# A change to a kernel

A Trainium2 kernel in raw Bass. Each change is traced through the code before it is run; then its result is given, and at the end why.

## The inputs

From the reference program:

~~~python
D_MODEL = 1024
BATCH = 1
SEQ = 256
DEPTH = 2
N_HEADS = 16
HEAD_DIM = D_MODEL // N_HEADS
N_KV_HEADS = 4
GROUP = N_HEADS // N_KV_HEADS
ROT_DIM = HEAD_DIM // 4
ROPE_THETA = 500000.0
WINDOW = 128
BLOCK = 128
CONV_WIDTH = D_MODEL
CONV_K = 3
D_FF = -(-8 * D_MODEL // (3 * 256)) * 256
Q_W = N_HEADS * HEAD_DIM
KV_W = N_KV_HEADS * HEAD_DIM
IN_COLS = Q_W + 2 * KV_W + 3 * CONV_WIDTH + 2 * D_MODEL
RMS_EPS = 1e-6
NEG_INF = -1e30
CHUNK = 64
N_A_LAYERS = DEPTH // 2
N_B_LAYERS = DEPTH - N_A_LAYERS
EPS = 1e-6
MA_HEADS = 8
MA_QK = 64
MA_V = D_MODEL // MA_HEADS
MA_CONV = 4
MA_QK_COLS = 2 * MA_HEADS * MA_QK
MA_PROJ = MA_QK_COLS + 2 * D_MODEL + 2 * MA_HEADS
SB_HEADS = 16
SB_DIM = D_MODEL // SB_HEADS
SB_BLOCK = 128
PEER_HEADS = 8
PEER_NKEYS = 128
PEER_EXPERTS = PEER_NKEYS * PEER_NKEYS
PEER_QDIM = 256
PEER_TOPK = 16
PEER_BLOCK = 128
_drawn_inputs = setup_inputs
def setup_inputs(seed=0):
    out = dict(first_inputs(seed))
    for name, value in second_inputs(seed + 1).items():
        if name != "x":
            out[name + "_2"] = value
    return out
def setup_inputs(seed=0):
    import zlib
    import numpy as np
    out = dict(_drawn_inputs(seed))
    spreads = {}
    factors = {'attn_sink': 8.0,
     'ada_b_2': 8.0,
     'norm_mix_g_2': 8.0,
     'norm_ffn_g_2': 8.0,
     'ma_hnorm_g_2': 8.0,
     'kv_ada_b_2': 8.0,
     'kv_norm_g_2': 8.0,
     'k_norm_g_2': 8.0,
     'sb_q_norm_g_2': 8.0}
    for name, (base, spread) in spreads.items():
        noise = np.random.default_rng([zlib.crc32(name.encode()), seed]).standard_normal(out[name].shape)
        drawn = base * np.exp(spread * noise) if base else spread * noise
        out[name] = __import__('jax').numpy.asarray(drawn.astype(out[name].dtype))
    for name, factor in factors.items():
        out[name] = (out[name] * factor).astype(out[name].dtype)
    return out
~~~

## The kernel

This version passes the check below. Parts that the changes do not touch are left out, as marked.

~~~python
import math
from contextlib import ExitStack
import numpy as np
import concourse.bass as bass
from concourse import mybir
F32 = mybir.dt.float32
F32R = mybir.dt.float32r
I32 = mybir.dt.int32
U32 = mybir.dt.uint32
ALU = mybir.AluOpType
ACT = mybir.ActivationFunctionType
AX = mybir.AxisListType
P = 128
D = 1024
SEQ = 256
NT = SEQ // P
KC = D // P
DEPTH = 2
# ... lines 19 to 25 left out
FC = D_FF // P
EPS = 1e-6
NEG = -1e30
R = 4
# ... lines 30 to 37 left out
ROOTS = "abs_reciprocal_sqrt_and_small"
D_UNITS = 4 + 4 + 4 + 4 + 4 + FC
A_UNITS = 4 + 2 + 4 + 6 + 4 + 4 + 4 + 4
G_PRE, G_FFN, CONVW = 0, KC, 2 * KC
NCOL = 2 * KC + 3 * KC
LSTM_HEADS, LSTM_QK, LSTM_V, LSTM_CONV = 8, 64, 128, 4
SB_HEADS, SB_DIM = 16, 64
PEER_HEADS, NKEYS, TOPK = 8, 128, 16
# ... lines 46 to 49 left out
PICKS = PEER_HEADS * TOPK
RING = 8
HALF_RING = RING // 2
# ... lines 53 to 59 stand in the diff
    for name, n in steps:
# ... lines 61 to 66 stand in the diff
    return [(("core", i), CORE) for i in range(len(STICK_GROUPS[t]) + 2)]
def plan_of(t):
    out, q, step = ((3, 3, 4), (2, 2, 3))[t]
# ... lines 70 to 75 stand in the diff
N_MIX, N_FFN, N_KV, LCONV = 0, 2 * KC, 4 * KC, 5 * KC
NCOL2 = 5 * KC + LSTM_CONV * KC
PEER_A_UNITS = 4 + 8 + 8 + 2
LSTM_A_UNITS = 6 + 8 + LSTM_HEADS + 4
TILE_A_UNITS = 10 + 2 + 2 + 2 + 4 + 4
SLOTS_B, R2, SLOTS_T = 16, 2, 12
# ... lines 82 to 88 stand in the diff
def build(nc, ins, out):
    ctx = ExitStack()
    with ctx:
        def sem(name):
            return ctx.enter_context(nc.semaphore(name))
        def psum(name):
            return ctx.enter_context(nc.psum_tensor(name, [P, 512], F32))
        def sb(name, shape, dt=F32, stack=ctx):
# ... lines 97 to 100 left out
        xn = sb("xn", [P, NT, D], F32, normed)
        normed.close()
        flo_b = sb("flo_b", [P, KC, SEQ], F32R)
        hT = sb("hT", [P, KC, SEQ])
# ... lines 105 to 109 left out
        rsb = sb("rsb", [P, 32])
        modA = sb("modA", [P, 5, KC])
        cols = sb("cols", [P, NCOL])
        ssx = sb("ssx", [P, NT])
        rsx = sb("rsx", [P, NT])
# ... lines 115 to 117 left out
        junk = sb("junk", [P, D])
        rsv, rsa = sb("rsv", [P, 32]), sb("rsa", [P, 32])
        first = ExitStack()
        def sa(name, shape, dt=F32):
# ... lines 122 to 130 left out
        def st(name, shape, dt=F32):
# ... lines 132 to 141 left out
        S = st("S", [P, 2, NT, SEQ])
# ... lines 143 to 161 left out
        grows = sb("grows", [P, 3, D])
        lstm = ExitStack()
        def sl(name, shape, dt=F32):
            return sb(name, shape, dt, lstm)
# ... lines 166 to 172 stand in the diff
        vaug = sl("vaug", [P, NT, LSTM_HEADS, LSTM_V + 1])
        so = sl("so", [P, NT, D])
        numS = sl("numS", [P, LSTM_HEADS, NT, LSTM_V + 1])
# ... lines 176 to 180 left out
        dcol = sl("dcol", [P, LSTM_HEADS, NT])
        rcol = sl("rcol", [P, LSTM_HEADS * NT])
        lstm.close()
        def se(name, shape, dt=F32):
            return sb(name, shape, dt)
        keysT = se("keysT", [P, 2, NKEYS])
# ... lines 187 to 189 left out
        sc = se("sc", [P, 2 * PEER_HEADS, NKEYS])
# ... lines 191 to 198 left out
        eidx = se("eidx", [P, NT, PICKS], I32)
# ... lines 200 to 203 left out
        ring_a = wring[:, R2:R].rearrange("p r k n -> p (r k n)").rearrange("p (r d) -> p r d", d=2 * D)
        ring_b = se("ring_b", [P, HALF_RING, 2 * D])
# ... lines 206 to 212 stand in the diff
        early.close()
        qpt = cand[:, :, :].rearrange("p h (a n) -> p (h a) n", a=2)
        def sk(name, shape, dt=F32):
            return sb(name, shape, dt)
        after = sk("after", [P, P])
# ... lines 218 to 228 left out
        pd = [psum("pd0"), psum("pd1")]
# ... lines 230 to 233 left out
        w_free = sem("w_free")
# ... lines 235 to 238 left out
        pd_full, pd_free = sem("pd_full"), sem("pd_free")
        pa_full, pa_free = sem("pa_full"), sem("pa_free")
# ... lines 241 to 266 left out
        cols2_in, lstm_in, stick_in, experts_in = sem("cols2_in"), sem("lstm_in"), sem("stick_in"), sem("experts_in")
        mod_ready = sem("mod_ready")
        grows_ready = sem("grows_ready")
        v_ready = sem("v_ready")
        qk_pre, qk_silu = sem("qk_pre"), sem("qk_silu")
        if_full, if_abs, if_log, if_sum, if_exp = sem("if_full"), sem("if_abs"), sem("if_log"), sem("if_sum"), sem("if_exp")
# ... lines 273 to 279 stand in the diff
        spm_ready, cum_full, cum_read = sem("spm_ready"), sem("cum_full"), sem("cum_read")
        ex_ready, a_exp, a_used = sem("ex_ready"), sem("a_exp"), sem("a_used")
        qp_ready, sc_ready, chosen = sem("qp_ready"), sem("sc_ready"), sem("chosen")
        g_arg, g_exp = sem("g_arg"), sem("g_exp")
        rows_free, wait_seen = sem("rows_free"), sem("wait_seen")
        w2_in, w2_free = [sem("w2_in0"), sem("w2_in1")], sem("w2_free")
        tss_ready, txn_ready, thT_ready = sem("tss_ready"), sem("txn_ready"), sem("thT_ready")
        mixed, experts_done, stick_done = sem("mixed"), sem("experts_done"), sem("stick_done")
        ty_rows, tyT_ready = sem("ty_rows"), sem("tyT_ready")
        row_in = [sem(f"row_in{i}") for i in range(RING)]
# ... lines 290 to 293 left out
        def slot(i):
            return wring[:, i % R]
# ... lines 296 to 305 left out
        def _(sp):
# ... lines 307 to 347 left out
            def small_lstm():
                sp.wait_ge(x_ready, NT * (2 * DEPTH + 1))
# ... lines 350 to 356 stand in the diff
                return [w[:, c * COLS:(c + 1) * COLS].rearrange("(k p) n -> p k n", p=P) for c in range(n)]
            sp.dma_start(cols2[:, :], ins["cols_b"]).then_inc(cols2_in, 16)
            sp.dma_start(adab[:, :], ins["ada_bias"]).then_inc(cols2_in, 16)
            for j, src in enumerate(cols_of("ma_w_in_2", 6) + cols_of("ma_w_out_2", 2) + 2 * cols_of("peer_w_q_2", 4)):
                if j == R:
                    small_lstm()
                if j == SLOTS_B - 4:
                    sp.wait_ge(mixed, 1)
                    sp.dma_start(keysT[:, :, :], ins["keysT"][0]).then_inc(experts_in, 16)
                    sp.dma_start(iota[:, :], ins["c_iota"]).then_inc(experts_in, 16)
                sp.wait_ge(w_free, S2 + j + 1)
                sp.dma_start(slot(j), src).then_inc(w_in_slot[j % R], 16)
            sp.wait_ge(w_free, S2 + SLOTS_B + R)
# ... lines 370 to 394 left out
        def _(pe):
# ... lines 396 to 401 left out
            def weights(l, i):
                pe.wait_ge(w_in_slot[i % R], l * LANDED_LAYER[i % R] + landed(i))
# ... lines 404 to 407 left out
                def mm(out_, lhsT, rhs, start, stop):
                    m = nc.tensor.matmul(out_, lhsT, rhs, start=start, stop=stop)
                    if owed[0] and not stop:
                        m.then_inc(w_free, 1)
                        owed[0] -= 1
                    return m
                def bank_d():
                    u = nd[0]
                    nd[0] += 1
                    pe.wait_ge(pd_free, l * D_UNITS + u + 1)
                    return pd[u % 2]
                def bank_a():
                    u = na[0]
                    na[0] += 1
                    pe.wait_ge(pa_free, l * A_UNITS + u + 1)
                    return pa[u % 2]
# ... lines 424 to 432 left out
                def row_unit(b, i, t, full, release):
                    for k in range(KC):
                        m = mm(b[:, :], hT[:, k, t * P:(t + 1) * P], slot(i)[:, k, :],
                                             start=(k == 0), stop=(k == KC - 1))
                    m.then_inc(full, 1)
                    if release:
                        used_up()
# ... lines 440 to 603 left out
            def bank_d():
                u = nd[0]
                nd[0] += 1
                pe.wait_ge(pd_free, u + 1)
                return pd[u % 2]
            def bank_a():
                u = na[0]
                na[0] += 1
                pe.wait_ge(pa_free, u + 1)
                return pa[u % 2]
            def mm(out_, lhsT, rhs, start, stop):
                m = nc.tensor.matmul(out_, lhsT, rhs, start=start, stop=stop)
                if owed[0] and not stop:
                    m.then_inc(w_free, 1)
                    owed[0] -= 1
# ... lines 619 to 625 stand in the diff
                owed[0] += t
            def col_unit(b, j, half, src, full):
# ... lines 628 to 631 left out
                m.then_inc(full, 1)
                owed[0] += half
            def to_columns(src, bank, full):
                for j in range(KC // 2):
                    b = bank()
                    for i in range(4):
                        c, t = 2 * j + i // 2, i % 2
                        m = nc.tensor.transpose(b[:, i * P:(i + 1) * P], src[:, t, c * P:(c + 1) * P], ident[:, :])
                    m.then_inc(full, 1)
            def tile_columns(bank, full, src):
                for half in range(2):
                    b = bank()
                    for i in range(4):
                        c = 4 * half + i
                        m = nc.tensor.transpose(b[:, i * P:(i + 1) * P], src[:, c * P:(c + 1) * P], ident[:, :])
                    m.then_inc(full, 1)
            def gate_row(c0):
                for half in range(2):
# ... lines 650 to 654 left out
                    m.then_inc(pa_full, 1)
            def gate_rows():
                pe.wait_ge(mod_ready, 1)
                for c0 in (2 * KC, 5 * KC, 11 * KC):
                    gate_row(c0)
            def experts_first():
# ... lines 661 to 691 stand in the diff
            def rows_back(t):
                for half in range(2):
                    b = bank_a()
# ... lines 695 to 708 stand in the diff
            pe.wait_ge(hT_ready, NT * (2 * DEPTH + 1))
# ... lines 710 to 713 left out
            pe.wait_ge(lstm_in, 64)
            for g in range(2):
                for k in range(KC):
# ... lines 717 to 723 stand in the diff
            pe.wait_ge(if_exp, 1)
            for i in range(4):
                src = (gg, gm)[i // 2]
# ... lines 727 to 743 left out
            def lstm_values(h):
                pe.wait_ge(pl_ready, h + 1)
                b = bank_a()
                n = LSTM_V + 1
# ... lines 748 to 766 stand in the diff
                    q = multiplied_rows[0]
                    multiplied_rows[0] += 1
                    if q % PICKS == 0 and tt:
                        pe.wait_ge(sums_read, tt)
                    pe.wait_ge(diag_ready, q + 1)
                    for half in range(2):
                        m = nc.tensor.matmul(pr[half][:, :], diag[:, q % DIAGS, :], row(q)[:, D + half * 512:D + (half + 1) * 512],
                                             start=(q % PICKS == 0), stop=(q % PICKS == PICKS - 1))
                    m.then_inc(rows_free, 1)
                if k == PICKS:
                    pe.drain().then_inc(sums_full, 1)
# ... lines 778 to 788 left out
            def second_layer(t):
# ... lines 790 to 860 left out
                pe.wait_ge(txn_ready, NT + 2 * t + 2)
                tile_columns(bank_d, pd_full, xn[:, t])
                weighted(tt, at["fcol1"])
                pe.wait_ge(thT_ready, NT + 2 * t + 2)
                rows_back(t)
                for j in range(8, 12):
# ... lines 867 to 869 left out
                    for c in range(4):
                        for k in range(KC):
                            i = nc.tensor.matmul(b[:, c * P:(c + 1) * P], wring[:, m % R2, k, c * P:(c + 1) * P], hT[:, k, cut],
                                                 start=(k == 0), stop=(k == KC - 1))
# ... lines 874 to 882 stand in the diff
            weighted(3, PICKS)
        @block.scalar
        def _(act):
            act.sem_inc(pa_free, 2)
            def squares(e):
                nc.scalar.preload_act_table_set(ROOTS)
                for t in range(NT):
# ... lines 890 to 892 left out
                    nc.scalar.activation(rsx[:, t:t + 1], ssx[:, t:t + 1], ACT.Abs_reciprocal_sqrt, bias=EPS, scale=1.0 / D).then_inc(ss_ready, 1)
# ... lines 894 to 897 left out
            with act.Fori(0, DEPTH) as l:
                na = [0]
                def take():
                    u = na[0]
                    na[0] += 1
                    act.wait_ge(pa_full, l * A_UNITS + u + 1)
                    return pa[u % 2][:, :]
# ... lines 905 to 970 left out
                for u in range(FC):
                    if u % 2 == 0:
                        upper_parts(u + 2)
                    act.wait_ge(pd_full, l * D_UNITS + 20 + u + 1)
                    act.wait_ge(silu_free, l * FC + u + 1)
                    nc.scalar.activation(silu[:, u % 2, :], pd[u % 2][:, 0:SEQ], ACT.Silu).then_inc(silu_ready, 1)
# ... lines 977 to 984 left out
            def take():
                u = na[0]
                na[0] += 1
                act.wait_ge(pa_full, u + 1)
# ... lines 989 to 1017 stand in the diff
                    nc.scalar.copy(hrow[:, t, half * 512:(half + 1) * 512], take()).then_inc(pa_free, 1)
            def exponents(n, t, h0, h1):
                act.wait_ge(g_arg, n + 1)
                nc.scalar.activation(wexp[:, t, h0:h1], wexp[:, t, h0:h1], ACT.Exp).then_inc(g_exp, 1)
            gated = [0]
            def gelus(tt, k):
                while gated[0] < (tt * PICKS + k) // PART:
                    g = gated[0]
                    gated[0] += 1
                    p = g * PART % PICKS
                    act.wait_ge(dots_ready, g + 1)
                    nc.scalar.activation(gel[:, p:p + PART], dots[:, p:p + PART], ACT.Gelu)
                    act.drain()
                    for i in range(p, p + PART):
                        nc.scalar.activation(gel[:, i:i + 1], gel[:, i:i + 1], ACT.Copy,
                                             scale=wexp[:, g * PART // PICKS % NT, i // TOPK, i % TOPK:i % TOPK + 1])
                    act.drain()
                    for q in range(g * PART, (g + 1) * PART):
# ... lines 1036 to 1058 stand in the diff
                if h < LSTM_HEADS:
# ... lines 1060 to 1072 stand in the diff
            gelus(1, PLAN[1]["first"])
            def second_layer(t):
                tile_squares(t, experts_done)
                cut = slice(t * P, (t + 1) * P)
                tt, at = 1 + t, PLAN[1 + t]
                gelus(tt, at["col1"])
                for n, dst in enumerate((krow[:, :], vrow[:, t], qrow[:, :])):
                    for j in range(2):
                        nc.scalar.copy(dst[:, j * 512:(j + 1) * 512], take()).then_inc(pa_free, 1)
# ... lines 1082 to 1121 left out
                for j in range(4):
                    nc.scalar.copy(flat(sc[:, 4 * j:4 * j + 4, :]), take()).then_inc(pa_free, 1)
                act.drain().then_inc(sc_ready, 1)
# ... lines 1125 to 1132 left out
        def _(pool):
            pool.wait_ge(c_ready, 1)
            with pool.Fori(0, ADA_CHUNKS // 2) as i:
                for a in range(2):
# ... lines 1137 to 1154 stand in the diff
            dve.sem_inc(cols_free, 1)
# ... lines 1156 to 1164 left out
            def rsqrt(y, total, n, eps=EPS):
# ... lines 1166 to 1181 left out
            def refined(y, v):
                a = rsa[:, 0:1]
                nc.vector.scalar_tensor_tensor(a, y, -0.5, y, ALU.mult, ALU.mult)
                dve.drain()
                nc.vector.tensor_tensor(a, a, v, ALU.mult)
                dve.drain()
                nc.vector.scalar_tensor_tensor(y, a, 1.5, y, ALU.add, ALU.mult)
                dve.drain()
# ... lines 1190 to 1206 left out
                def take():
                    u = nd[0]
                    nd[0] += 1
                    dve.wait_ge(pd_full, l * D_UNITS + u + 1)
                    return pd[u % 2]
# ... lines 1212 to 1381 left out
            def take():
                u = nd[0]
                nd[0] += 1
                dve.wait_ge(pd_full, u + 1)
                return pd[u % 2]
# ... lines 1387 to 1398 left out
            def norm(n, outs):
                normed_rows(2 * DEPTH + n)
                for t in range(NT):
                    cut = slice(t * P, (t + 1) * P)
                    for j in range(2):
                        b = take()
                        for m, dst in outs:
                            for i in range(4):
                                c = 4 * j + i
                                nc.vector.tensor_scalar(dst[:, c, cut], b[:, i * P:(i + 1) * P], modA[:, m, c:c + 1], shift(m)[:, c:c + 1],
                                                        ALU.mult, ALU.add)
# ... lines 1410 to 1432 stand in the diff
                        for i in range(4):
                            c = 4 * half + i
                            nc.vector.tensor_scalar(dst[:, c, :], b[:, i * P:(i + 1) * P], modA[:, m, c:c + 1], shift(m)[:, c:c + 1],
                                                    ALU.mult, ALU.add)
                    dve.drain()
# ... lines 1438 to 1443 stand in the diff
                nc.vector.tensor_reduce(ss, sq.rearrange("p (h d) -> p h d", d=n), AX.X, ALU.add)
                dve.drain()
                rsqrt(rs, ss, n)
                v3 = v.rearrange("p (h d) -> p h d", d=n)
                nc.vector.tensor_tensor(v3, v3, rs.unsqueeze(2).to_broadcast([P, rs.shape[1], n]), ALU.mult)
                dve.drain()
            norm(0, [(0, hT)])
            dve.wait_ge(lstm_in, 64)
# ... lines 1452 to 1454 left out
            for j in range(KC // 2):
                b = take()
                nc.vector.tensor_copy(preT[:, 2 * j:2 * j + 2, LSTM_CONV - 1:], b[:, :].rearrange("p (c n) -> p c n", c=2)).then_inc(pd_free, 1)
# ... lines 1458 to 1489 left out
            dve.wait_ge(gcol_full, 1)
# ... lines 1491 to 1497 stand in the diff
                                                   ALU.subtract, ALU.max)
# ... lines 1499 to 1510 stand in the diff
            nc.vector.tensor_tensor(dcol[:, :, :], dcol[:, :, :], gcol[:, 2:4, :].rearrange("p t h -> p h t"), ALU.max)
# ... lines 1512 to 1533 stand in the diff
                dve.drain()
# ... lines 1535 to 1547 left out
                spread()
# ... lines 1549 to 1556 stand in the diff
                nc.vector.tensor_copy(topf[:, h], topi[:, h])
# ... lines 1558 to 1594 left out
                nc.vector.tensor_tensor(wexp[:, t, h], wexp[:, t, h], wsum[:, h].unsqueeze(2).to_broadcast([P, nh, TOPK]), ALU.mult)
# ... lines 1596 to 1602 stand in the diff
                    m.then_inc(dots_ready, 1)
# ... lines 1604 to 1720 left out
def columns(a):
    return a.reshape(a.shape[:-1] + (-1, P)).swapaxes(-1, -2)
AS_THEY_COME = ["x", "w_in", "attn_sink", "w_attn_proj", "w_conv_proj", "w_out", "g_post_mix",
                "w_gate", "w_up", "w_down", "g_post_ffn", "c_2", "ma_w_in_2", "ma_w_out_2", "kv_w_2", "k_norm_g_2",
                "sb_w_q_2", "sb_q_norm_g_2", "sb_w_out_2", "peer_w_q_2"]
def kernel(**inputs):
# ... lines 1727 to 1729 left out
    sent = {k: a[k] for k in AS_THEY_COME}
# ... lines 1731 to 1733 left out
    sent["cols_b"] = np.concatenate([columns(a["norm_mix_g_2"].reshape(-1)), columns(a["norm_ffn_g_2"].reshape(-1)),
                                     columns(a["kv_norm_g_2"]), lconv], axis=1)
# ... lines 1736 to 1742 stand in the diff
    nc = bacc.Bacc("TRN2", target_bir_lowering=False, num_devices=1)
    arrays, ins = {}, {}
    for name, v in sent.items():
        arrays[f"in_{name}"] = np.ascontiguousarray(v)
        ins[name] = nc.dram_tensor(f"in_{name}", v.shape, mybir.dt.from_np(v.dtype), kind="ExternalInput").ap()
# ... lines 1748 to 1750 left out
~~~

## The check

Each version is built for the chip and then run in the instruction-level simulator with its race detector on. The run must end, and the outputs must be finite and agree with the reference within bounds. A version can fail by a data race, a semaphore race, a deadlock, NaN or inf, wrong values, a read of memory that it has not written, or a refusal by the build. The simulator fills memory that was never written with NaN and refuses most reads of bytes that still belong to an earlier tile. The race detector takes semaphore waits and drains, with what follows from them, as order. Queue order serves between TensorE's matmuls and transposes, except in the row-tile case below; on another engine it does not order a compute instruction's write after an earlier compute instruction's read, whatever the distance. It also counts as data races, when nothing orders them, two engines on one PSUM bank and 32-partition quadrant, reads included; two matmuls from different row tiles of one tiling mode into one bank and quadrant; and two Pool instructions in which different Q7 cores both read or both write the same 16 partitions, the cores being counted from each operand's start partition. A wait on an engine's compute instruction covers its earlier compute instructions. Most reads of SBUF or PSUM bytes last written under another tensor's name are refused, padding included.

## Change 1, to the kernel above

~~~diff
--- before.py
+++ after.py
@@ -53,7 +53,7 @@
 PART = 2
 DIAGS = 8
 CORE = 4
-CHOICES = [[(0, 0, 4), (0, 4, 8)], [(0, 0, 8)], [(1, 0, 8)], [(1, 0, 8)]]
+CHOICES = [[(0, 0, 2), (0, 2, 8)], [(0, 0, 8)], [(1, 0, 8)], [(1, 0, 8)]]
 CHOICES_BEFORE = [0, 2, 3, 4, 5]
 def counted(first, steps):
     out = []
@@ -61,6 +61,12 @@
         first += n
         out.append((name, first))
     return dict(out)
+def entry(q):
+    return q % HALF_RING if q < RING else q % RING
+def ring_use(q):
+    return sum(entry(i) == entry(q) for i in range(min(q, RING) + 1)) + max(0, q // RING - 1) if q < 2 * RING else ring_use(q - RING) + 1
+def ring_last(q):
+    return max([i for i in range(max(0, q - 2 * RING), q) if entry(i) == entry(q)], default=-1)
 def choice(name, n):
     return [((name, i), n) for i in range(11)]
 def groups_of(t):
@@ -70,6 +76,7 @@
     return counted(0, [("first", 2), ("norm", 2), ("cols", 4), ("col0", 2), ("col1", 2)] + [(("in", j), 3) for j in range(6)]
                    + [("heads", 2)] + groups_of(t) + [("o", 2), ("out0", out), ("out1", out), ("fnorm", 2), ("fcols", 2), ("fcol0", 1), ("fcol1", 1)]
                    + [(("q", j), q) for j in range(4)] + [("keys", 2)] + choice("choose", step))
+EARLY = (0, 2, 4, 6)
 def multiplied(k):
     return k if k == PICKS else max(0, (k - 1) // PART * PART)
 S2 = DEPTH * SLOTS_A
@@ -82,7 +89,7 @@
 STICK_GROUPS = [[[h + p + 2 * i for i in range(4)] for h in (0, 8) for p in range(2)],
                 [[h + p + 2 * i for i in range(2)] for h in (0, 4, 8, 12) for p in range(2)]]
 STICK_BEFORE = [0, len(STICK_GROUPS[0])]
-PLAN = [counted(0, [(("part", i), n) for i, n in enumerate((0, 0, 0, 2, 0, 2, 2, 2, 2, 2, 2))] + choice("choose", 4)),
+PLAN = [counted(0, [(("part", i), n) for i, n in enumerate((0, 2, 2, 2, 2, 2, 2, 3, 3, 3, 3))] + choice("choose", 4)),
         plan_of(0), plan_of(1), {"first": 2}]
 assert max(max(p.values()) for p in PLAN) <= PICKS
 STICK_FULL = [DEPTH * A_UNITS + LSTM_A_UNITS + PEER_A_UNITS + TILE_A_UNITS * t + 11 for t in range(NT)]
@@ -166,7 +173,7 @@
         biglm = sl("biglm", [P, 3 * P])
         wg = sl("wg", [P, KC, 2 * LSTM_HEADS])
         bif = sl("bif", [LSTM_HEADS, 2])
-        hng = sl("hng", [P, D])
+        hng = sl("hng", [P, KC])
         preT = sl("preT", [P, KC, SEQ + LSTM_CONV - 1])
         lcv = sl("lcv", [P, 2, SEQ])
         qkT = sl("qkT", [P, KC, SEQ])
@@ -206,7 +213,7 @@
         diag = junk[:, :].rearrange("p (r n) -> p r n", n=P)
         assert DIAGS * P == D
         def row(q):
-            return (ring_a, ring_b)[q % RING // HALF_RING][:, q % HALF_RING, :]
+            return (ring_b, ring_a)[entry(q) // HALF_RING][:, entry(q) % HALF_RING, :]
         early = ExitStack()
         qp0 = sb("qp0", [P, NT, 2 * PEER_HEADS, P], F32, early)
         sc1 = sb("sc1", [P, 2 * PEER_HEADS, NKEYS], F32, early)
@@ -273,7 +280,7 @@
         gcol_full, gcol_ready = sem("gcol_full"), sem("gcol_ready")
         m_full, m_read, st_full, st_read = sem("m_full"), sem("m_read"), sem("st_full"), sem("st_read")
         d_pre, d_ready, pl_ready = sem("d_pre"), sem("d_ready"), sem("pl_ready")
-        num_ready, y_rows = sem("num_ready"), sem("y_rows")
+        num_ready, so_ready, y_rows = sem("num_ready"), sem("so_ready"), sem("y_rows")
         yT_ready = sem("yT_ready")
         srow_ready, sqk_ready, sT_ready = sem("srow_ready"), sem("sqk_ready"), sem("sT_ready")
         z_full, z_read, sL_ready = sem("z_full"), sem("z_read"), sem("sL_ready")
@@ -350,7 +357,7 @@
                 sp.dma_start(biglm[:, :], ins["c_biglm"]).then_inc(lstm_in, 16)
                 sp.dma_start(wg[:, :, :], ins["ma_w_in_2"][0, :, 6 * COLS:6 * COLS + 16].rearrange("(k p) n -> p k n", p=P)).then_inc(lstm_in, 16)
                 sp.dma_start(bif[:, :], ins["b_if"]).then_inc(lstm_in, 16)
-                sp.dma_start(hng[:, :], ins["hnorm"].partition_broadcast(P).rearrange("p a n -> p (a n)")).then_inc(lstm_in, 16)
+                sp.dma_start(hng[:, :], ins["hnorm"]).then_inc(lstm_in, 16)
             def cols_of(name, n, l=0):
                 w = ins[name]
                 w = w[l] if len(w.shape) == 3 else w
@@ -619,7 +626,8 @@
                 return m
             def weights(j):
                 pe.wait_ge(w_in_slot[j % R], DEPTH * LANDED_LAYER[j % R] + 16 * (j // R + 1))
-            def row_unit(b, j, t, src, full):
+            def row_unit(b, j, t, src, full, arrived=lambda j: None):
+                arrived(j)
                 for k in range(KC):
                     m = mm(b[:, :], src[:, k, t * P:(t + 1) * P], slot(j)[:, k, :], k == 0, k == KC - 1)
                 m.then_inc(full, 1)
@@ -661,31 +669,45 @@
                 def columns_of_tile(t):
                     pe.wait_ge(txn_ready, t + 1)
                     tile_columns(bank_d, pd_full, xn[:, t])
-                def queries(t, js):
-                    for j in js:
-                        m = NT * 4 + t * 4 + j
-                        weights(m)
-                        b = bank_a()
-                        for c in range(4):
-                            for k in range(KC):
-                                i = mm(b[:, c * P:(c + 1) * P], slot(m)[:, k, c * P:(c + 1) * P], hT[:, k, t * P:(t + 1) * P],
-                                       k == 0, k == KC - 1)
-                        i.then_inc(pa_full, 1)
-                        owed[0] += 1
+                def queries(t, j):
+                    m = NT * 4 + t * 4 + j
+                    weights(m)
+                    b = bank_a()
+                    for c in range(4):
+                        for k in range(KC):
+                            i = mm(b[:, c * P:(c + 1) * P], slot(m)[:, k, c * P:(c + 1) * P], hT[:, k, t * P:(t + 1) * P],
+                                   k == 0, k == KC - 1)
+                    i.then_inc(pa_full, 1)
+                    owed[0] += 1
+                def keys(t, q4):
+                    pe.wait_ge(qp_ready, 4 * t + q4 + 1)
+                    key_bank(lambda hp: qp0[:, t, hp, :], q4)
+                pe.wait_ge(yT_ready, 1)
+                row_unit(bank_d(), 6, 0, hT, pd_full, weights)
+                row_unit(bank_d(), 7, 0, hT, pd_full, weights)
+                pe.wait_ge(yT_ready, 2)
+                row_unit(bank_d(), 6, 1, hT, pd_full)
                 columns_of_tile(0)
+                row_unit(bank_d(), 7, 1, hT, pd_full)
                 pe.wait_ge(thT_ready, 1)
+                queries(0, 0)
                 rows_back(0)
-                queries(0, (0, 1))
+                queries(0, 1)
+                pe.wait_ge(experts_in, 32)
+                keys(0, 0)
+                queries(0, 2)
+                keys(0, 1)
                 columns_of_tile(1)
-                queries(0, (2, 3))
-                pe.wait_ge(experts_in, 32)
-                for t in range(NT):
-                    if t:
-                        pe.wait_ge(thT_ready, t + 1)
-                        rows_back(t)
-                        queries(t, range(4))
-                    pe.wait_ge(qp_ready, t + 1)
-                    key_scores(lambda hp: qp0[:, t, hp, :])
+                queries(0, 3)
+                keys(0, 2)
+                pe.wait_ge(thT_ready, 2)
+                rows_back(1)
+                keys(0, 3)
+                for j in range(4):
+                    queries(1, j)
+                    weighted(0, EARLY[j], False)
+                for q4 in range(4):
+                    keys(1, q4)
                 pe.drain().then_inc(w_free, 1)
                 owed[0] = 0
                 gate_row(8 * KC)
@@ -695,14 +717,15 @@
                     for i in range(4):
                         m = nc.tensor.transpose(b[:, i * P:(i + 1) * P], hT[:, 4 * half + i, t * P:(t + 1) * P], ident[:, :])
                     m.then_inc(pa_full, 1)
+            def key_bank(q, q4):
+                b = bank_a()
+                for i in range(4):
+                    hp = 4 * q4 + i
+                    m = nc.tensor.matmul(b[:, i * P:(i + 1) * P], q(hp), keysT[:, hp % 2, :], start=True, stop=True)
+                m.then_inc(pa_full, 1)
             def key_scores(q):
                 for q4 in range(4):
-                    b = bank_a()
-                    for i in range(4):
-                        hp = 4 * q4 + i
-                        m = nc.tensor.matmul(b[:, i * P:(i + 1) * P], q(hp), keysT[:, hp % 2, :], start=True, stop=True)
-                    m.then_inc(pa_full, 1)
-            gate_rows()
+                    key_bank(q, q4)
             for t in range(NT):
                 pe.wait_ge(xn_ready, NT * 2 * DEPTH + t + 1)
                 tile_columns(bank_d, pd_full, xn[:, t])
@@ -717,7 +740,7 @@
                     m = mm(pr[0][0:LSTM_HEADS, g * SEQ:(g + 1) * SEQ], wg[:, k, g * LSTM_HEADS:(g + 1) * LSTM_HEADS], hT[:, k, :],
                            k == 0, k == KC - 1)
             m.then_inc(if_full, 1)
-            for j in range(2, 6):
+            for j in range(2, 4):
                 weights(j)
                 for t in range(NT):
                     row_unit(bank_a(), j, t, hT, pa_full)
@@ -748,19 +771,27 @@
                 nc.tensor.matmul(b[:, 0:n], Pl[:, h % 2, 0:P], vaug[:, 0, h, :], start=True, stop=True)
                 nc.tensor.matmul(b[:, n:2 * n], Pl[:, h % 2, P:2 * P], vaug[:, 0, h, :], start=True, stop=False)
                 nc.tensor.matmul(b[:, n:2 * n], Pl[:, h % 2, 2 * P:3 * P], vaug[:, 1, h, :], start=False, stop=True).then_inc(pa_full, 1)
+            gate_bank = []
+            def gate_half(h):
+                j, t, first = 4 + h // 4, h // 2 % NT, h % 2 == 0
+                if first:
+                    weights(j)
+                    gate_bank.append(bank_d())
+                for k in range(KC // 2 * (h % 2), KC // 2 * (h % 2 + 1)):
+                    m = mm(gate_bank[-1][:, :], hT[:, k, t * P:(t + 1) * P], slot(j)[:, k, :], k == 0, k == KC - 1)
+                if not first:
+                    m.then_inc(pd_full, 1)
+                    owed[0] += t
             for h in range(LSTM_HEADS + 1):
                 if h < LSTM_HEADS:
                     lstm_scores(h)
                 if h:
+                    gate_half(h - 1)
                     lstm_values(h - 1)
-            pe.wait_ge(y_rows, 1)
-            to_columns(xn, bank_a, pa_full)
-            pe.wait_ge(yT_ready, 1)
+            gate_rows()
             for t in range(NT):
-                for j in (6, 7):
-                    weights(j)
-                    row_unit(bank_d(), j, t, hT, pd_full)
-            experts_first()
+                pe.wait_ge(y_rows, t + 1)
+                tile_columns(bank_a, pa_full, xn[:, t])
             multiplied_rows = [0]
             def weighted(tt, k, late=True):
                 while multiplied_rows[0] < tt * PICKS + (multiplied(k) if late else k):
@@ -874,9 +905,10 @@
                     i.then_inc(pa_full, 1)
                     used2()
                     weighted(tt, at["q", j - 8])
-                pe.wait_ge(qp_ready, NT + t + 1)
+                pe.wait_ge(qp_ready, 4 * NT + t + 1)
                 key_scores(lambda hp: qpt[:, hp, :])
                 weighted(tt, PICKS)
+            experts_first()
             weighted(0, PICKS)
             for t in range(NT):
                 second_layer(t)
@@ -989,29 +1021,40 @@
                 return pa[u % 2][:, :]
             def flat(v):
                 return v.rearrange("p c n -> p (c n)")
-            def columns_out(dst, ready):
-                for j in range(KC // 2):
-                    nc.scalar.copy(flat(dst[:, 2 * j:2 * j + 2, :]), take()).then_inc(pa_free, 1)
-                act.drain().then_inc(ready, 1)
             def experts_first():
-                tile_squares(0, mixed)
+                nc.scalar.preload_act_table_set(ROOTS)
+                for t in range(NT):
+                    tile_squares(t, mixed, True)
+                def query(t, j):
+                    nc.scalar.copy(flat(qp0[:, t, 4 * j:4 * j + 4, :]), take()).then_inc(pa_free, 1)
+                    act.drain().then_inc(qp_ready, 1)
+                def key(t, q4):
+                    nc.scalar.copy(flat((sc, sc1)[t][:, 4 * q4:4 * q4 + 4, :]), take()).then_inc(pa_free, 1)
+                    act.drain().then_inc(sc_ready, 1)
+                query(0, 0)
                 rows_back(0)
-                for t in range(NT):
-                    if t:
-                        rows_back(t)
-                    for j in range(4):
-                        if (t, j) == (0, 1):
-                            tile_squares(1, mixed)
-                        nc.scalar.copy(flat(qp0[:, t, 4 * j:4 * j + 4, :]), take()).then_inc(pa_free, 1)
-                    act.drain().then_inc(qp_ready, 1)
-                    for q4 in range(4):
-                        nc.scalar.copy(flat((sc, sc1)[t][:, 4 * q4:4 * q4 + 4, :]), take()).then_inc(pa_free, 1)
-                    act.drain().then_inc(sc_ready, 1)
+                query(0, 1)
+                key(0, 0)
+                query(0, 2)
+                key(0, 1)
+                query(0, 3)
+                key(0, 2)
+                rows_back(1)
+                key(0, 3)
+                exponents(0, 0, *CHOICES[0][0][1:])
+                for j in range(4):
+                    query(1, j)
+                    gelus(0, EARLY[j])
+                for q4 in range(4):
+                    key(1, q4)
                 for half in range(2):
                     nc.scalar.copy(grows[:, 0, half * 512:(half + 1) * 512], take()).then_inc(pa_free, 1)
-            def tile_squares(t, done):
+            def tile_squares(t, done, seeded=False):
                 act.wait_ge(done, t + 1)
                 nc.scalar.activation(xn[:, t, :], x[:, t, :], ACT.Square, accum_out=ssx[:, t:t + 1])
+                if seeded:
+                    act.drain()
+                    nc.scalar.activation(rsx[:, t:t + 1], ssx[:, t:t + 1], ACT.Abs_reciprocal_sqrt, bias=EPS, scale=1.0 / D)
                 act.drain().then_inc(tss_ready, 1)
             def rows_back(t):
                 for half in range(2):
@@ -1036,23 +1079,24 @@
                         if q >= DIAGS:
                             act.wait_ge(rows_free, q - DIAGS + 1)
                         nc.scalar.activation(diag[:, q % DIAGS, :], ident[:, :], ACT.Copy, scale=gel[:, q % PICKS:q % PICKS + 1]).then_inc(diag_ready, 1)
-            for half in range(6):
-                nc.scalar.copy(grows[:, half // 2, (half % 2) * 512:(half % 2 + 1) * 512], take()).then_inc(pa_free, 1)
-            act.drain().then_inc(grows_ready, 1)
             act.wait_ge(if_abs, 1)
             nc.scalar.activation(ge[:, :], ge[:, :], ACT.Exp, scale=-1.0)
             act.drain()
             nc.scalar.activation(gl[:, :], ge[:, :], ACT.Ln, bias=1.0).then_inc(if_log, 1)
-            for j in range(KC // 2):
+            def silu_columns(j):
                 act.wait_ge(qk_pre, j + 1)
                 nc.scalar.activation(qkT[:, 2 * j:2 * j + 2, :], qkT[:, 2 * j:2 * j + 2, :], ACT.Silu).then_inc(qk_silu, 1)
-            for j in range(2):
-                for t in range(NT):
-                    nc.scalar.copy(vaug[:, t, 4 * j:4 * j + 4, 0:LSTM_V], take().rearrange("p (h v) -> p h v", v=LSTM_V)).then_inc(pa_free, 1)
+            def v_rows(j, t):
+                nc.scalar.copy(vaug[:, t, 4 * j:4 * j + 4, 0:LSTM_V], take().rearrange("p (h v) -> p h v", v=LSTM_V)).then_inc(pa_free, 1)
+            silu_columns(0)
+            v_rows(0, 0)
+            silu_columns(1)
+            v_rows(0, 1)
+            silu_columns(2)
+            silu_columns(3)
+            v_rows(1, 0)
+            v_rows(1, 1)
             act.drain().then_inc(v_ready, 1)
-            for j in range(2):
-                for t in range(NT):
-                    nc.scalar.activation(so[:, t, j * 512:(j + 1) * 512], take(), ACT.Sigmoid).then_inc(pa_free, 1)
             act.wait_ge(if_sum, 1)
             nc.scalar.activation(gm[:, :], gm[:, :], ACT.Exp, scale=-1.0).then_inc(if_exp, 1)
             for h in range(LSTM_HEADS + 1):
@@ -1060,13 +1104,35 @@
                     act.wait_ge(d_pre, h + 1)
                     nc.scalar.activation(Dt[:, h % 2, :], Dt[:, h % 2, :], ACT.Exp, scale=-1.0).then_inc(d_ready, 1)
                 if h:
-                    nc.scalar.copy(numS[:, h - 1].rearrange("p t v -> p (t v)"), take()[:, 0:2 * (LSTM_V + 1)]).then_inc(pa_free, 1)
+                    b = take()
+                    nc.scalar.copy(numS[:, h - 1].rearrange("p t v -> p (t v)"), b[:, 0:2 * (LSTM_V + 1)])
+                    for t in range(NT):
+                        at, i = t * (LSTM_V + 1), (h - 1) * NT + t
+                        m = nc.scalar.activation(junk[:, i % KC * P:(i % KC + 1) * P], b[:, at:at + LSTM_V], ACT.Square, accum_out=rsb[:, i:i + 1])
+                    m.then_inc(pa_free, 1)
+                    act.drain()
+                if h and h % 2 == 0:
+                    u = DEPTH * D_UNITS + 8 + h // 2 - 1
+                    j, t = (h // 2 - 1) // NT, (h // 2 - 1) % NT
+                    act.wait_ge(pd_full, u + 1)
+                    nc.scalar.copy(so[:, t, j * 512:(j + 1) * 512], pd[u % 2][:, :]).then_inc(pd_free, 1)
             act.drain().then_inc(num_ready, 1)
-            columns_out(hT, yT_ready)
+            for t in range(NT):
+                nc.scalar.activation(so[:, t, :], so[:, t, :], ACT.Sigmoid).then_inc(so_ready, 1)
+            for half in range(6):
+                nc.scalar.copy(grows[:, half // 2, (half % 2) * 512:(half % 2 + 1) * 512], take()).then_inc(pa_free, 1)
+            act.drain().then_inc(grows_ready, 1)
+            for t in range(NT):
+                for half in range(2):
+                    b = take()
+                    for i in range(4):
+                        c = 4 * half + i
+                        m = nc.scalar.activation(hT[:, c, t * P:(t + 1) * P], b[:, i * P:(i + 1) * P], ACT.Copy, scale=hng[:, c:c + 1])
+                    m.then_inc(pa_free, 1)
+                act.drain().then_inc(yT_ready, 1)
             experts_first()
-            exponents(0, 0, 0, 4)
             gelus(0, PLAN[0]["part", 7])
-            exponents(1, 0, 4, 8)
+            exponents(1, 0, *CHOICES[0][1][1:])
             gelus(0, PLAN[0]["choose", 7])
             exponents(2, 1, 0, 8)
             gelus(0, PICKS)
@@ -1137,18 +1203,19 @@
                     pool.wait_ge(ada_free, 2 * i + a + 1)
                     pool.sem_inc(wait_seen, 1)
                     pool.dma_start(aring[:, a, :], ins["ada_rows"][bass.ds(2 * i + a, 1)].rearrange("a p n -> p (a n)")).then_inc(ada_in[a], 16)
-            pool.wait_ge(w_free, S2 + SLOTS_B + R)
             for tt in range(DEPTH * NT):
                 for p in range(PICKS):
                     q = tt * PICKS + p
+                    if q == RING + HALF_RING:
+                        pool.wait_ge(w_free, S2 + SLOTS_B + R)
                     for i, (_, h0, _) in enumerate(CHOICES[tt]):
                         if p == h0 * TOPK:
                             pool.wait_ge(chosen, CHOICES_BEFORE[tt] + i + 1)
-                    if q >= RING:
-                        pool.wait_ge(rows_free, q - RING + 1)
+                    if q >= HALF_RING and ring_last(q) >= 0:
+                        pool.wait_ge(rows_free, ring_last(q) + 1)
                     pool.sem_inc(wait_seen, 1)
                     pool.indirect_dma_start(out=row(q), out_offset=None, in_=ins["peer_uv"],
-                                            in_offset=bass.IndirectOffsetOnAxis(ap=eidx[:, tt % NT, p:p + 1], axis=0)).then_inc(row_in[q % RING], 16)
+                                            in_offset=bass.IndirectOffsetOnAxis(ap=eidx[:, tt % NT, p:p + 1], axis=0)).then_inc(row_in[entry(q)], 16)
         @block.vector
         def _(dve):
             dve.sem_inc(pd_free, 2)
@@ -1410,23 +1477,28 @@
                         dve.drain()
                         dve.sem_inc(pd_free, 1)
                     dve.sem_inc(hT_ready, 1)
+            def gated_half(t, g, half):
+                c = slice(half * 512, (half + 1) * 512)
+                b = take()
+                nc.vector.tensor_tensor(xn[:, t, c], b[:, :], grows[:, g, c], ALU.mult).then_inc(pd_free, 1)
+            def gated_sum(t, done):
+                dve.drain()
+                nc.vector.tensor_tensor(x[:, t, :], x[:, t, :], xn[:, t, :], ALU.add).then_inc(done, 1)
             def add_gated(t, g, between, done):
                 for half in range(2):
-                    c = slice(half * 512, (half + 1) * 512)
-                    b = take()
-                    nc.vector.tensor_tensor(xn[:, t, c], b[:, :], grows[:, g, c], ALU.mult).then_inc(pd_free, 1)
+                    gated_half(t, g, half)
                     between(3)
-                dve.drain()
-                nc.vector.tensor_tensor(x[:, t, :], x[:, t, :], xn[:, t, :], ALU.add)
-                dve.drain()
-                dve.sem_inc(done, 1)
-            def tile_norm(t, k, outs, between=lambda n: None):
+                gated_sum(t, done)
+                dve.drain()
+            def tile_normed(t, k, seeded=False):
                 dve.wait_ge(tss_ready, k + 1)
-                rsqrt(rsx[:, t:t + 1], ssx[:, t:t + 1], D)
-                nc.vector.tensor_scalar(xn[:, t, :], x[:, t, :], rsx[:, t:t + 1], None, ALU.mult)
-                dve.drain()
-                dve.sem_inc(txn_ready, 1)
-                between(3)
+                if seeded:
+                    nc.vector.tensor_scalar(rsv[:, 0:1], ssx[:, t:t + 1], 1.0 / D, EPS, ALU.mult, ALU.add)
+                    refined(rsx[:, t:t + 1], rsv[:, 0:1])
+                else:
+                    rsqrt(rsx[:, t:t + 1], ssx[:, t:t + 1], D)
+                nc.vector.tensor_scalar(xn[:, t, :], x[:, t, :], rsx[:, t:t + 1], None, ALU.mult).then_inc(txn_ready, 1)
+            def tile_modulated(outs, between=lambda n: None):
                 for half in range(2):
                     b = take()
                     for m, dst in outs:
@@ -1438,6 +1510,10 @@
                     dve.sem_inc(pd_free, 1)
                     between(2)
                 dve.sem_inc(thT_ready, 1)
+            def tile_norm(t, k, outs, between):
+                tile_normed(t, k)
+                between(3)
+                tile_modulated(outs, between)
             def head_norm(v, sq, ss, rs, gain, n, scale):
                 nc.vector.tensor_tensor(sq, v, v, ALU.mult)
                 dve.drain()
@@ -1491,7 +1567,7 @@
             nc.vector.tensor_copy(gcol[:, :, :].rearrange("p a h -> p (a h)"), pr[1][:, 0:4 * LSTM_HEADS])
             dve.drain()
             dve.sem_inc(gcol_ready, 1)
-            for h in range(LSTM_HEADS):
+            def decay(h):
                 dve.wait_ge(m_full, h + 1)
                 for s_, (a0, a1, m0) in enumerate(((0, SEQ, 0), (SEQ, 3 * P, P))):
                     nc.vector.scalar_tensor_tensor(Dt[:, h % 2, a0:a1], pr[h % 2][:, m0:SEQ], gcol[:, s_, h:h + 1], biglm[:, a0:a1],
@@ -1499,12 +1575,17 @@
                 dve.drain()
                 dve.sem_inc(d_pre, 1)
                 dve.sem_inc(m_read, 1)
+            decay(0)
+            for h in range(LSTM_HEADS):
+                if h + 1 < LSTM_HEADS:
+                    decay(h + 1)
                 dve.wait_ge(d_ready, h + 1)
                 dve.wait_ge(st_full, h + 1)
                 nc.vector.scalar_tensor_tensor(Pl[:, h % 2, :], pr[2 + h % 2][:, 0:3 * P], LSTM_QK ** -0.5, Dt[:, h % 2, :], ALU.mult, ALU.mult)
                 dve.drain()
                 dve.sem_inc(st_read, 1)
                 dve.sem_inc(pl_ready, 1)
+            nd[0] += 4
             dve.wait_ge(num_ready, 1)
             nc.vector.scalar_tensor_tensor(dcol[:, :, :], numS[:, :, :, LSTM_V], -1.0, numS[:, :, :, LSTM_V], ALU.mult, ALU.max)
             dve.drain()
@@ -1512,22 +1593,30 @@
             dve.drain()
             nc.vector.reciprocal(dcol[:, :, :], dcol[:, :, :])
             dve.drain()
+            ratio, squared = dcol[:, :, :].rearrange("p h t -> p (h t)"), rsb[:, 0:LSTM_HEADS * NT]
+            for _ in range(2):
+                nc.vector.tensor_tensor(squared, squared, ratio, ALU.mult)
+                dve.drain()
+            rsqrt(rcol[:, :], squared, LSTM_V)
+            nc.vector.tensor_tensor(ratio, ratio, rcol[:, :], ALU.mult)
+            dve.drain()
             for t in range(NT):
                 nc.vector.tensor_tensor(xn[:, t, :].rearrange("p (h v) -> p h v", v=LSTM_V), numS[:, :, t, 0:LSTM_V],
                                         dcol[:, :, t].unsqueeze(2).to_broadcast([P, LSTM_HEADS, LSTM_V]), ALU.mult)
-            dve.drain()
-            flat_xn = xn[:, :, :].rearrange("p t n -> p (t n)")
-            head_norm(flat_xn, numS[:, :, :, :].rearrange("p h t v -> p (h t v)")[:, 0:NT * D], rsb[:, 0:16], rcol[:, :], None, LSTM_V, 1.0)
-            nc.vector.tensor_tensor(xn[:, :, :], xn[:, :, :], hng[:, :].unsqueeze(1).to_broadcast([P, NT, D]), ALU.mult)
-            dve.drain()
-            nc.vector.tensor_tensor(xn[:, :, :], xn[:, :, :], so[:, :, :], ALU.mult)
-            dve.drain()
-            dve.sem_inc(y_rows, 1)
+                dve.drain()
+                dve.wait_ge(so_ready, t + 1)
+                nc.vector.tensor_tensor(xn[:, t, :], xn[:, t, :], so[:, t, :], ALU.mult).then_inc(y_rows, 1)
             dve.wait_ge(grows_ready, 1)
-            for t in range(NT):
-                add_gated(t, 0, lambda n: None, mixed)
-            for t in range(NT):
-                tile_norm(t, t, [(1, hT[:, :, t * P:(t + 1) * P])])
+            for half in range(2):
+                gated_half(0, 0, half)
+            gated_sum(0, mixed)
+            tile_normed(0, 0, True)
+            gated_half(1, 0, 0)
+            tile_modulated([(1, hT[:, :, 0:P])])
+            gated_half(1, 0, 1)
+            gated_sum(1, mixed)
+            tile_normed(1, 1, True)
+            tile_modulated([(1, hT[:, :, P:SEQ])])
             def top16(src, vals, idxs, heads, spread):
                 for i in heads:
                     nc.vector.max(vals(i)[:, 0:8], src(i))
@@ -1549,8 +1638,7 @@
             def choose(n, t, spread=lambda: None):
                 l, h0, h1 = [c for tile in CHOICES for c in tile][n]
                 own = sc1 if l == 0 and t else sc
-                if h0 == 0:
-                    dve.wait_ge(sc_ready, NT * l + t + 1)
+                dve.wait_ge(sc_ready, 4 * NT + t + 1 if l else 4 * t + h1 // 2)
                 nh, h, p = h1 - h0, slice(h0, h1), slice(h0 * TOPK, h1 * TOPK)
                 top16(lambda i: own[:, i, :], lambda i: top[:, i // 2, i % 2, :],
                       lambda i: topi[:, i // 2, i % 2, :], range(2 * h0, 2 * h1), spread)
@@ -1596,7 +1684,7 @@
                 dve.drain()
             dotted = [0]
             def dot(q):
-                dve.wait_ge(row_in[q % RING], 16 * (q // RING + 1))
+                dve.wait_ge(row_in[entry(q)], 16 * ring_use(q))
                 m = nc.vector.tensor_tensor_reduce(out=row(q)[:, 0:D], in0=row(q)[:, 0:D], in1=hrow[:, q // PICKS % NT, :], scale=1.0,
                                                    scalar=0.0, op0=ALU.mult, op1=ALU.add, accum_out=dots[:, q % PICKS:q % PICKS + 1])
                 if q % PART == PART - 1:
@@ -1736,7 +1824,7 @@
     sent["ada_bias"] = columns(np.concatenate([a["ada_b_2"].reshape(-1), a["kv_ada_b_2"]]))
     sent["ada_rows"] = np.concatenate([a["ada_w_2"].transpose(0, 2, 1).reshape(-1, P, D), a["kv_ada_w_2"].T.reshape(-1, P, D)])
     sent["b_if"] = a["ma_b_if_2"].reshape(2, LSTM_HEADS).T
-    sent["hnorm"] = a["ma_hnorm_g_2"].reshape(1, D)
+    sent["hnorm"] = columns(a["ma_hnorm_g_2"].reshape(D))
     sent["keysT"] = a["peer_sub_keys_2"].transpose(0, 3, 1, 2)
     sent["peer_uv"] = np.concatenate([a["peer_u_2"], a["peer_v_2"]], axis=2).reshape(DEPTH * EXPERTS, 2 * D)
     sent.update(tables())
~~~

### Trace

1. Hunks in order.
   - CHOICES: tile 0 is split at head 2.
   - New `entry`, `ring_use` and `ring_last` compute ring indices and semaphore counts. EARLY and the first PLAN change.
   - `hng` shrinks to [P, KC], and its DMA and host array change to match.
   - `row` picks `ring_b` first. `so_ready` is added. PE `row_unit` gains `arrived`.
   - PE `experts_first` interleaves output row units, queries, keys and early expert rows. `key_bank` is split out and `gate_rows` moves.
   - Gate row units move to `pd` through `gate_half`. The transposes of xn become per tile.
   - `qp_ready` and `sc_ready` counts change.
   - ACT: head squares go into `junk`/`rsb`, sigmoid runs over `so`, and hT is scaled by `hng`. Order changes too.
   - Pool: the `w_free` wait moves to q = 12, and there are new `rows_free` and `row_in` indices.
   - DVE: `decay` runs one head ahead, the norm is factored, and `choose` and `dot` get new waits.

2. `pd` units in the LSTM layer. Before the head loop PE takes 4 for the transposes and 4 for the column units, so u = 0..7. `gate_half` takes a bank at h-1 = 0, 2, 4, 6, giving u = 8..11. ACT waits on `DEPTH * D_UNITS + 8 + h // 2 - 1` at h = 2, 4, 6, 8, again 8..11, and DVE does `nd[0] += 4`. Could unit 9's `pd_free` wait be met by ACT's increment for 8 while DVE's for 7 is missing? DVE frees 7 in the `preT` copy loop, before it reaches `gcol_ready`, `d_pre` and `pl_ready`. Unit 9 starts after `lstm_values(0)`, which waits for `pl_ready`, so 7 is already freed.

3. `pd` units in `experts_first`. PE issues 12 = (slot 6, t0), 13 = (7, t0), 14 = (6, t1), 15 and 16 = columns of tile 0, 17 = (7, t1), 18 and 19 = columns of tile 1. DVE takes 12 and 13 in `gated_half(0, 0, half)`, 14 in `gated_half(1, 0, 0)`, 15 and 16 in `tile_modulated`, then 17, 18 and 19. The orders agree. PE issues 17 before it waits on `thT_ready`, so no cycle forms.

4. `pa` order. PE: q00, two rows_back, q01, k00, q02, k01, q03, k02, two rows_back, k03, q10..q13, k10..k13, gate row. ACT takes exactly that list. `qp_ready` reaches 8, and the later wait `4 * NT + t + 1` is 9 and 10. `sc_ready`: choice 0 waits 4*0 + 2//2 = 1, choice 1 waits 4, choice 2 waits 8, layer 1 waits 9 and 10. The counts are consistent.

5. The `hng` change. ACT scales transposed columns c of y by `hng[:, c:c + 1]`. The feature is c*128 + partition, which is what `columns(...)` delivers. The gain is per column of y and commutes with the sigmoid product. `lstm_in` still gets its DMA increment. The norm factor: rsb holds the sum of squares of the numerators, multiplied twice by 1/d, then rsqrt, then times 1/d. That equals the normalisation of the divided rows.

6. Aliasing of `keysT` with LSTM buffers. The keysT DMA waits only for `mixed` >= 1, while ACT may still read `hng` for tile 1. The region begins with `biglm` (1536 bytes), then `wg` (512), `bif`, `hng`. keysT takes the first 1024 bytes. The size of `iota` and its neighbours is in left-out lines, so this stays undecided.

7. Ring placement. Entries for q = 0..7 are 0,1,2,3,0,1,2,3 and for q = 8..15 they are 0..7. Entries 0..3 are `ring_b`, and 4..7 are `ring_a`, the upper wring slots. The first use of `ring_a` is q = 12, exactly where Pool waits for `w_free`. `ring_last`: q = 4 gives 0, q = 8 gives 4, q = 9 gives 5, q = 12 gives -1, q = 16 gives 8, q = 20 gives 12. Overwrites are guarded by the right `rows_free` value.

8. Does `ring_use` match the number of DMAs that have used each entry? For q < 16 it sums over `range(min(q, RING) + 1)`, plus `max(0, q // RING - 1)`, which is 0 there.
   - q = 0: 1. q = 4: i = 0, 4, so 2. q = 7: i = 3, 7, so 2. All correct.
   - q = 8: i = 0, 4, 8, so 3. Correct.
   - q = 9: the range ends at i = 8, so only i = 1, 5 match, giving 2. DMAs 1, 5 and 9 have used entry 1, so 3 is due.
   - q = 10 and 11: likewise 2 where 3 is due.
   - q = 12: no i in 0..8 has entry 4, giving 0 where 1 is due. 13, 14 and 15 likewise.
   - q = 17: ring_use(9)+1 = 3 where 4 is due. q = 20: 1 where 2 is due. The deficit persists for seven of eight entries.

9. What does the deficit do? `dot(9)` runs `dve.wait_ge(row_in[entry(q)], 16 * ring_use(q))`, that is `row_in[1] >= 32`. DMAs 1 and 5 give 32, and `dot(5)` already waited for that. The gather for q = 9 adds the third 16 and nobody awaits it before `row(q)[:, 0:D]` is read and overwritten. Is there another path? Pool's gather waits on `rows_free` and then signals only `row_in[1]`. `wait_seen` is incremented before the DMA is issued, so it says nothing of landing. `row_in[0] >= 48` for q = 8 concerns another DMA, and the Trainium skill's DMA page says that completion is not in issue order and only the full increment means landed. No printed path orders them.

10. The value rows follow the same fault. PE reads `row(q)[:, D + ...]` after `diag_ready`, which comes from `gel`, which comes from `dots_ready`, which comes from the unguarded dot. PE's read of row 9 is therefore unordered with the gather too. For q = 12, `wait_ge(row_in[4], 0)` passes at once, so DVE can touch ring_a with no order to the gather, or to PE's last reads of those weight slots.

11. Could it hang or be a semaphore race first? Waits too small cannot block. The value 32 on `row_in[1]` can come only from DMAs 1 and 5, because gather 9 waits for `rows_free` >= 6, after row 5's use. So the defect is in memory order, not in the semaphore. Wrong values would follow, but the detector sees the unordered pair first.

12. Forecast: the layout, bank and count changes elsewhere hold as far as printed. `ring_use` undercounts from q = 9, so `dot(9)` reads and writes a ring row while its gather is unordered with it. This holds on every schedule, and it should be reported as a data race on `ring_b`. The iota overlap in step 6 is only possible, and would be of the same kind.

Verdict before the run: it fails with a data race (chance of passing: 3 in 100).

### Result

The version failed with a data race.

~~~text
RaceCondition: Single-core race (core 0)
READ(ring_b) without proper synchronization with prior op WRITE(ring_b) that updates row_in1 to 48, but this READ only waited on row_in1 >= 32. The prior op is SDMA packets on SWDGE queue 0 (qPoolDynamic) engines 0,1,2,3,4,5,6,7,8,9,10,11,12,13,14,15 (#121 on engine 0).
Prior Instruction I-9997 :  PL DMACopy out=[dt.float32@ring_b_set+2048:[[8192, 128], [1, 2048]]] in=[dt.float32@in_peer_uv_set:[[2048, 32768], [1, 2048]], dt.int32@eidx_set+9:[[256, 128], [1, 1]], R[Pool_last_index_9995]] queue=qPoolDynamic mode=Copy oob_is_err=True cce_op=AluOpType.bypass single_packet=False ant_dge_precooked=False  update:S[row_in1]+=16
Current Instruction I-14251 : DVE TENSOR_TENSOR_REDUCE wait:S[row_in1]>=32 out=[dt.float32@ring_b_set+2048:[[8192, 128], [1, 1024]], dt.float32@dots_set+9:[[128, 128], [1, 1]]] in=[dt.float32@ring_b_set+2048:[[8192, 128], [1, 1024]], dt.float32@hrow_set:[[2048, 128], [1, 1024]], 0, 1] isa_opcode=174 verify=True op_name=TENSOR_TENSOR_REDUCE rd1_en=True subdim=0 shape=CustomDveShape.TTSS imm2=0.0 row=1 perf_max=0 stateful=False 
~~~

## Trying a fix

Step 8 found it: the message's DVE read is `dot(9)`, waiting for `row_in1` at 32, while gather 9 raises it to 48. `ring_use` must count every use through q, so `min(q, RING)` is the faulty cap; mending it there serves entries 1 to 7 at every turn.

~~~diff
--- before.py
+++ after.py
@@ -65,5 +65,5 @@
     return q % HALF_RING if q < RING else q % RING
 def ring_use(q):
-    return sum(entry(i) == entry(q) for i in range(min(q, RING) + 1)) + max(0, q // RING - 1) if q < 2 * RING else ring_use(q - RING) + 1
+    return sum(entry(i) == entry(q) for i in range(q + 1)) if q < 2 * RING else ring_use(q - RING) + 1
 def ring_last(q):
     return max([i for i in range(max(0, q - 2 * RING), q) if entry(i) == entry(q)], default=-1)
~~~

Rows 9 to 11 now wait for 48 and rows 12 to 15 for 16; each later turn adds 16, matching its gather. The larger waits stay reachable: gather 9 needs six rows freed, which `EARLY` supplies, and gather 12 needs a `w_free` count that depends on no dot past row 5. The early keysT and iota loads beside reads of `hng`, and orders in left-out lines, remain the risk of a hidden second fault. Chance of passing: 88 in 100.

The patched version deadlocked.

~~~text
DeadlockException: Deadlock detected!
simulate(): machine quiescent with 42 timeline(s) still parked — deadlock:
  core 0 I-10888: parked on SemWait { wait: SyncWait { sync_type: semaphore, id: 202, ant_name: Some("rows_free"), wait_mode: sem_ge_imm, wait_value: Some(181), wait_reg: None }, receive_overhead_ns: 8 }
  core 0 I-14982: parked on SemWait { wait: SyncWait { sync_type: semaphore, id: 116, ant_name: Some("pa_full"), wait_mode: sem_ge_imm, wait_value: Some(123), wait_reg: None }, receive_overhead_ns: 7 }
  core 0 I-14983: parked on DeviceAcquire { device: Engine { engine: DVE, component: WAIT_STAGE }, role: OTHER, parts: DeviceParts { mask: 65535, mode: 0 } }
  core 0 I-428: parked on SemWait { wait: SyncWait { sync_type: semaphore, id: 206, ant_name: Some("w2_free"), wait_mode: sem_ge_imm, wait_value: Some(7), wait_reg: None }, receive_overhead_ns: 0 }
[cut]
~~~

### A second try, on top of the first

The reported race is gone; a second fault that it hid now shows. One timeline waits for `pa_full` at 123; the next entry is held at DVE's wait stage, so the waiter is likely DVE. `STICK_FULL[0]` is 64 + 26 + 22 + 11 = 123, with `LSTM_A_UNITS` at 26. Change 1 moved the four gate row units from `bank_a` to `bank_d` in `gate_half`. What remains on `pa` is six gate rows, four value units, eight heads and four transposes: 22. The 11th unit of the tile therefore brings 119, and the wait asks for four units too many. Gather 188, waiting for `rows_free` at 181, and `w2_free` at 7 likely stall behind it. Correcting the constant mends both entries of `STICK_FULL`.

~~~diff
--- before.py
+++ after.py
@@ -84,5 +84,5 @@
 NCOL2 = 5 * KC + LSTM_CONV * KC
 PEER_A_UNITS = 4 + 8 + 8 + 2
-LSTM_A_UNITS = 6 + 8 + LSTM_HEADS + 4
+LSTM_A_UNITS = 6 + 4 + LSTM_HEADS + 4
 TILE_A_UNITS = 10 + 2 + 2 + 2 + 4 + 4
 SLOTS_B, R2, SLOTS_T = 16, 2, 12
~~~

The waits become 119 and 143, the counts after the same units of each tile as before the change. `PEER_A_UNITS` still recounts to 22: four rows, eight queries, eight key banks and two gate halves. Four is even, so bank parity is unchanged. The remaining risk is a further count in left-out lines that rests on the moved units, or an overlap in SBUF; the run has already got past the experts' first tile. Chance of passing: 88 in 100.

The patched version passed the check.

The pass confirms both patches together; the patched version was not run on a chip. They cure both faults: a row's wait now includes its own gather, and `STICK_FULL` counts the units that `pa` really carries. The first adds only the order that was due, the second only takes back four units that the wait asked for too many, and neither gives up any part of the change. The line that waits at 123 is left out; its value points to `STICK_FULL[0]`, and the pass with that constant mended bears this out. Which engine waits at 123, and that the other parked waits follow from it, was a guess at left-out lines.

## Why change 1 failed

For the race, the rule is in the message: a read of a gathered row must wait for the count that includes that row's own gather, unless something else orders the read after that gather. The Trainium skill's DMA page says that only the full increment means the data landed. Before the change each row had one entry, `q % RING`, and its wait was `16 * (q // RING + 1)`, which always included the latest gather. On a chip old row contents could enter the dot product, so the harm is real (not run).

For the deadlock, a wait written as an absolute unit count must reach the unit that it needs and must not exceed what the producer can issue without the waiter. If it asks for more than that, it never ends. Before the change the eight row units on `pa`, for slots 2 to 5, made the constant right. The Trainium skill's page on hangs names unsatisfiable semaphore waits as a usual cause, so a chip could be expected to hang there too (not run).

The trace in hindsight. The forecast of the data race was right, and steps 8 and 9 decided it.

Three steps hold a false clause. Step 12 says that the "count changes elsewhere hold as far as printed". `LSTM_A_UNITS` was not changed with the moved gate units, and with `ring_use` mended the kernel deadlocked. Step 2 followed these units to `pd`, but no step recounted the total that they left on `pa`. Step 11 rules out a hang for waits that are too small; this one was too large.

Step 6 is false where it says that the keysT DMA "waits only for `mixed` >= 1, while ACT may still read `hng` for tile 1". SP first loads j = 11, whose wait for `w_free` at `S2 + j + 1` needs slot 7 freed, if `w_free` starts at `R`, as the wait for `S2 + SLOTS_B + R` implies; the starting count itself is in left-out lines. PE frees slot 7 only after its wait for `yT_ready` at 2, so ACT has by then finished with `hng`, wherever `iota` lies. Step 10 is false where it denies order between `dot(12)` and "PE's last reads of those weight slots". `dot(8)` comes earlier on DVE and waits for `row_in[0]` at 48, so for gather 8, which waits for `rows_free` at 5; PE frees row 4 only after `queries(1, 3)`, the last reader of those slots. Step 10's PE read, and its q = 12 read against the gather, were not reported by a run.

To carry over. When a ring's entry mapping stops being uniform, list the uses of each entry past the first wrap and compare the computed semaphore count with that list. When units move from one bank pair to another, recount the constants that total them.
